# A change to a kernel

A Trainium2 kernel in raw Bass. Each change is traced through the code before it is run; then its result is given, and at the end why.

## The inputs

From the reference program:

~~~python
D_MODEL = 1024
BATCH = 1
SEQ = 512
DEPTH = 1
MEM_LEN = 256
CONV_WIDTH = D_MODEL // 2
CONV_K = 3
ATT_HEADS = 8
HEAD_DIM = 64
ATT_WIDTH = ATT_HEADS * HEAD_DIM
KV_GROUPS = 2
Q_PER_KV = ATT_HEADS // KV_GROUPS
KV_WIDTH = KV_GROUPS * HEAD_DIM
MIX_WIDTH = CONV_WIDTH + ATT_WIDTH
CMP_BLOCK = 32
CMP_STRIDE = 16
CMP_HIDDEN = 256
SLC_BLOCK = 64
N_SELECT = 16
WINDOW = 512
Q_BLOCK = 128
ROPE_THETA = 10000.0
X_HEADS = 4
X_HEAD_DIM = D_MODEL // X_HEADS
D_FF = -(-8 * D_MODEL // (3 * 256)) * 256
EPS = 1e-6
FORCE = 1e4
W_IN_COLS = 3 * CONV_WIDTH + ATT_WIDTH + 6 * KV_WIDTH + 3 * ATT_HEADS
DEPTH_2 = 2
N_HEADS = 16
N_KV_HEADS = 2
GROUP = N_HEADS // N_KV_HEADS
ROT_DIM = HEAD_DIM // 4
ROPE_THETA_2 = 500000.0
WINDOW_2 = 128
BLOCK = 128
CONV_CH = D_MODEL // 2
CONV_WIDTH_2 = 31
D_FF_2 = -(-(8 * D_MODEL) // (3 * 256)) * 256
Q_W = N_HEADS * HEAD_DIM
KV_W = N_KV_HEADS * HEAD_DIM
IN_W = Q_W + 2 * KV_W + 2 * CONV_CH + 2 * D_MODEL
_drawn_inputs = setup_inputs
def setup_inputs(seed=0):
    out = dict(first_inputs(seed))
    for name, value in second_inputs(seed + 1).items():
        if name != "x":
            out[name + "_2"] = value
    return out
def setup_inputs(seed=0):
    import zlib
    import numpy as np
    out = dict(_drawn_inputs(seed))
    spreads = {}
    factors = {'pe_kc': 4.572,
     'norm_mix_2': 8.0,
     'q_norm_2': 8.0,
     'k_norm_2': 8.0,
     'sinks_2': 8.0,
     'conv_b_2': 5.647,
     'conv_ln_g_2': 8.0,
     'conv_ln_b_2': 8.0,
     'norm_ffn_2': 4.779}
    for name, (base, spread) in spreads.items():
        noise = np.random.default_rng([zlib.crc32(name.encode()), seed]).standard_normal(out[name].shape)
        drawn = base * np.exp(spread * noise) if base else spread * noise
        out[name] = __import__('jax').numpy.asarray(drawn.astype(out[name].dtype))
    for name, factor in factors.items():
        out[name] = (out[name] * factor).astype(out[name].dtype)
    return out
~~~

## The kernel

This version passes the check below. Parts that the changes do not touch are left out, as marked.

~~~python
from contextlib import ExitStack
import concourse.bass as bass
from concourse import mybir
import numpy as np
F32 = mybir.dt.float32
# ... lines 6 to 11 stand in the diff
P = 128
T = 512
D = 1024
DT = D // P
# ... lines 16 to 19 left out
HD = 64
EPS = 1e-6
LAYERS = 2
NCMP = (T - 32) // 16 + 1
WINDOWS = 2 * NCMP
TAPS = 31
PAD = TAPS - 1
HT = T // 2
NEG = -1e30
# ... lines 29 to 56 left out
        self.n0, self.slot, self.n, self.round = n0, n0 % SLOTS, n0, n0 // SLOTS
        self.first = n0 < SLOTS and turn is None
# ... lines 59 to 64 left out
def build(nc, w, x, mem, pos, pack, tables, cmask, w2, wg, rope2, out):
    ctx = ExitStack()
    with ctx:
        def sem(name):
            return ctx.enter_context(nc.semaphore(name))
        where = [(nc.sbuf_base + 63) // 64 * 64]
        def place(name, shape, dt=F32, cursor=where):
            size = int(np.prod(shape[1:])) * (2 if dt == BF16 else 4)
            t = nc.alloc_sbuf_tensor_at(name, shape, dt, offset=cursor[0])
            cursor[0] += (size + 31) // 32 * 32
            assert cursor[0] <= nc.sbuf_usable_end, (name, cursor[0])
            return t
        gains = place("gains", [P, PACK_W])
        ident = place("ident", [P, P])
        ones = place("ones", [P, P])
        ident_b = place("ident_b", [P, P], BF16)
        mask_b = place("mask_b", [P, 2 * P], BF16)
# ... lines 82 to 86 left out
        neg_sink = place("neg_sink", [P, LAYERS, 16])
        small = place("small", [P, 64])
        jcol = place("jcol", [P, 64])
        where[0] = (where[0] + 127) // 128 * 128
# ... lines 91 to 99 left out
        acc = place("acc", [P, T])
# ... lines 101 to 132 left out
        kc2 = place("kc2", [HD, 2, NCMP], F32, a)
        kcm = place("kcm", [P, 2, 32], F32, a)
# ... lines 135 to 167 left out
        sg_at = a[0]
        sga = place("sga", [P, DT, T], F32, a)
# ... lines 170 to 186 stand in the diff
            c = _cols[name][0] + k
            if layer is None:
                return gains[:, c:c + 1]
            return gains[:, bass.ds(layer * LAYER_W + c, 1)]
        def ki(t, slot):
            return t[:, slot, :].rearrange("p (k c) -> p k c", k=8)
        raw_in = [sem(f"raw_in{s}") for s in range(SLOTS)]
        hi_ready, lo_ready, unit_done = sem("hi_ready"), sem("lo_ready"), sem("unit_done")
        x_in = [sem(f"x_in{k}") for k in range(5)]
        first_in, second_in, ident_in = sem("first_in"), sem("second_in"), sem("ident_in")
        first_gains_in, first_hi, first_lo = sem("first_gains_in"), sem("first_hi"), sem("first_lo")
        gains_in, out_done = sem("gains_in"), sem("out_done")
        const_ready, mask_ready = sem("const_ready"), sem("mask_ready")
        sq_ready, acc_ready, stat_done, std_ready, inv_ready, row_done, r_ready = (sem(n) for n in (
            "sq_ready", "acc_ready", "stat_done", "std_ready", "inv_ready", "row_done", "r_ready"))
        mem_hi, mem_lo = sem("mem_hi"), sem("mem_lo")
        pre_hi, pre_lo, h_ready, t_ready, y_ready = (sem(n) for n in (
            "pre_hi", "pre_lo", "h_ready", "t_ready", "y_ready"))
        NORM_MIX, NORM_MEM, NORM_MIXP, NORM_X, NORM_XP, NORM_F, NORM_FP, NORM_L = range(8)
        half_done = sem("half_done")
# ... lines 207 to 225 left out
        def split_hi(act, u):
            act.wait_ge(raw_in[u.slot], (u.round + 1) * 16)
            if not u.first:
                act.wait_ge(unit_done, u.n - 2)
            act.activation(w_hi[:, u.slot, :], w_raw[:, u.slot, :], ACT.Copy).then_inc(hi_ready, 1)
# ... lines 231 to 316 left out
        def products(pe, u, m, k, kx_, pair, start, stop, hi, lo, width=T, chunks=8, to=None, at=0):
# ... lines 318 to 369 left out
        def third_unit(pe, u, norm, before=0):
# ... lines 371 to 425 left out
        def ffn_up_act(act, first, call, layer, ahead=False):
# ... lines 427 to 438 left out
        def ffn_up_dve(dve, first, norm, call, layer, ahead=False):
# ... lines 440 to 516 left out
        def _(sp):
# ... lines 518 to 521 left out
            sp.dma_start(ident[:, :], tables[:, 0:P]).then_inc(ident_in, 16)
# ... lines 523 to 525 left out
            sp.dma_start(pos_i[:, :], pos.to_broadcast([P, T])).then_inc(first_in, 16)
# ... lines 527 to 539 left out
            for k in range(DT):
                sp.wait_ge(h_ready, H_LAYERS + 16 * LAYERS - DT + k + 1)
                sp.dma_start(out[:, k, :], h[:, k, :]).then_inc(out_done, 16)
            sp.wait_ge(out_done, 16 * DT)
        q_ready, kv_ready, vtok_ready, gate_step, gate_ready = (sem(n) for n in (
            "q_ready", "kv_ready", "vtok_ready", "gate_step", "gate_ready"))
        square_r_ready, fill_half, fill_out, hi_half, lo_half = (sem(n) for n in (
            "square_r_ready", "fill_half", "fill_out", "hi_half", "lo_half"))
        setup_step, sin_ready = sem("setup_step"), sem("sin_ready")
        GATE_SPLIT, SINKS_NEGATED = 9, 10
        rot_done, rope_cos, rope_sin, rope_done, kx_ready = (sem(n) for n in (
# ... lines 551 to 558 stand in the diff
        j_s, j_max, j_neg, j_exp, j_rec, j_w, j_t, j_pta, j_ptd, j_pv, j_o = (sem("job_" + n) for n in (
            "scores", "max", "neg", "exp", "recip", "weight", "turned", "turned_copied_act",
            "turned_copied_dve", "pv", "out"))
        ao_sq, ao_std, ao_inv, ao_n, ao_t = (sem("attn_norm_" + n) for n in ("squares", "std", "inv", "scaled", "turned"))
        JOBS = QB * 8
        root_step, ROOT_STEPS = sem("root_step"), 3
        csq_added = sem("conv_squares_added")
        root_cols = [jcol[:, c:c + QB] for c in (10, 26, 42)]
        def inverse_root(pool):
            x_, y_, t_ = root_cols
            for n in range(ROOT_STEPS):
# ... lines 570 to 574 left out
                pool.tensor_scalar(t_, t_, -0.5, 1.5, ALU.mult, ALU.add).then_inc(root_step, 1)
# ... lines 576 to 645 left out
        def mixer1_pe(pe):
# ... lines 647 to 736 left out
            mm.then_inc(kc_step, 1)
            gated_chunks(3)
            pe.wait_ge(kc_step, 2)
            pe.matmul(bank[0:HD, 5, 0:2 * NCMP], perm[0:HD, 0:HD], kc2[:, :, :].rearrange("p g c -> p (g c)"),
                      start=True, stop=True).then_inc(kc_step, 1)
# ... lines 742 to 748 left out
            def compressed_values():
                pe.wait_ge(hc_ready, 2)
                pe.wait_ge(fill_out, 4)
                for g in range(2):
                    for m in range(2):
                        mm = pe.matmul(bank[0:NCMP, 6, g * HD:(g + 1) * HD], hc[:, 1, m, g * NCMP:(g + 1) * NCMP],
                                       w2_s[:, 1, m, :], start=(m == 0), stop=(m == 1))
# ... lines 756 to 762 stand in the diff
                if i == 1:
                    pe.wait_ge(hc_ready, 2)
# ... lines 765 to 769 left out
                for m in range(4):
                    for e in range(2):
                        mm = pe.matmul(bank[:, b0 + e, m * 32:(m + 1) * 32], qT[HD * e:HD * e + HD, m, i * P:(i + 1) * P],
                                       kcm[HD * e:HD * e + HD, m // 2, :], start=False, stop=(m == 3))
                mm.then_inc(j_s, 1)
            def c_turn(i):
# ... lines 776 to 778 left out
                for e in range(2):
                    c0 = (2 * (i % 2) + e) * P
                    mm = pe.transpose(bank[:, 4, c0:c0 + P], e_c[:, i % 2, e * P:(e + 1) * P], ident[:, :])
                mm.then_inc(j_t, 1)
            def c_values(i):
                pe.wait_ge(j_pta, i + 1)
                if i == 0:
                    pe.wait_ge(vblk_ready, 4)
# ... lines 787 to 792 left out
            def scores(j):
# ... lines 794 to 807 left out
            def turn(j):
# ... lines 809 to 815 left out
                for e in range(2):
                    for k in range(i + 1):
                        b_, c0 = (4 + e, k * P) if wide(j) else (4, (2 * e + k) * P)
                        mm = pe.transpose(bank[:, b_, c0:c0 + P], prob[:, j % 2, e, k * P:(k + 1) * P], ident[:, :])
                mm.then_inc(j_t, 1)
            def values(j):
# ... lines 822 to 826 left out
                for e in range(2):
                    c0 = (j % 2) * 2 * HD + e * HD
# ... lines 829 to 896 left out
        def mixer1_act(act):
# ... lines 898 to 936 left out
            act.activation(ident_b[:, :], ident[:, :], ACT.Copy).then_inc(mask_ready, 1)
            act.activation(mask_b[:, :], stage[:, 0:2 * P], ACT.Copy).then_inc(mask_ready, 1)
# ... lines 939 to 983 left out
                act.activation(hc[:, kv, :, :].rearrange("p m c -> p (m c)"), bank[:, 2 * kv + 1, 0:2 * WINDOWS], ACT.Copy).then_inc(hc_ready, 1)
            hidden(0)
# ... lines 986 to 993 stand in the diff
            act.wait_ge(vc_done, 1)
            act.wait_ge(const_ready, 3)
            for m in range(4):
                act.activation(vblk[m * 32:m * 32 + NCMP, m * HD:(m + 1) * HD], bank[0:NCMP, 6, (m // 2) * HD:(m // 2 + 1) * HD],
                               ACT.Copy).then_inc(vblk_ready, 1)
# ... lines 999 to 1001 left out
            def c_copy(i):
# ... lines 1003 to 1005 left out
                c0 = 2 * (i % 2) * P
                act.activation(pt_c[:, i % 2, :], bank[:, 4, c0:c0 + 2 * P], ACT.Copy).then_inc(j_pta, 1)
# ... lines 1008 to 1077 left out
        def jsm(j, a_, e=None):
            c = 16 * (j % 4) + a_
            return jcol[:, c:c + 2] if e is None else jcol[:, c + e:c + e + 1]
        def mixer1_dve(dve):
# ... lines 1082 to 1129 left out
            for kv in range(2):
                pe_col = gains[:, _cols["pe_v" if kv else "pe_k"][0]:][:, 0:16]
                dve.tensor_tensor(xf[:, kv, :, :], xf[:, kv, :, :], pe_col.unsqueeze(2).to_broadcast([P, 16, WINDOWS]), ALU.add).then_inc(xf_pe, 1)
# ... lines 1133 to 1137 left out
            def gated_out(f):
# ... lines 1139 to 1145 left out
                elif f < 8:
                    dve.wait_ge(square_r_ready, 1)
                    dve.tensor_tensor(z[:, m, :], src, acc[:, :], ALU.mult).then_inc(fill_out, 1)
# ... lines 1149 to 1171 left out
            dve.wait_ge(kc_step, 3)
            rot = bank[0:HD, 5, 0:2 * NCMP].rearrange("p (g c) -> p g c", g=2)
            dve.tensor_tensor(rot, rot, sinT[0:HD, ends].unsqueeze(1).to_broadcast([HD, 2, NCMP]), ALU.mult).then_inc(kc_rope, 1)
            dve.tensor_tensor(kc2[:, :, :], kc2[:, :, :], cosT[0:HD, ends].unsqueeze(1).to_broadcast([HD, 2, NCMP]), ALU.mult).then_inc(kc_rope, 1)
            dve.wait_ge(kc_rope, 2)
# ... lines 1177 to 1183 stand in the diff
            split_lo(dve, Unit(11))
            split_lo(dve, Unit(12))
            def csm(i, a_):
                return small[:, 32 * (i % 2) + a_:32 * (i % 2) + a_ + 8]
            def c_softmax(i):
# ... lines 1189 to 1197 left out
                dve.tensor_tensor(e_c[:, i % 2, :].rearrange("p (e m c) -> p e m c", e=2, m=4), s,
                                  v(csm(i, 8)).unsqueeze(3).to_broadcast([P, 2, 4, 32]), ALU.add).then_inc(c_sub, 1)
            def c_weights(i):
                dve.wait_ge(j_exp, i + 1)
                dve.tensor_reduce(csm(i, 16), e_c[:, i % 2, :].rearrange("p (h c) -> p h c", c=32), AX, ALU.add).then_inc(c_sum, 1)
# ... lines 1203 to 1231 left out
            def combine(j):
# ... lines 1233 to 1239 left out
                for e in range(2):
# ... lines 1241 to 1245 left out
                    c0 = (j % 2) * 2 * HD + e * HD
# ... lines 1247 to 1314 left out
        def xsm(j, a_, e=None):
            c = 8 * (j % 4) + a_
            return small[:, c:c + 2] if e is None else small[:, c + e:c + e + 1]
        def cross_pe(pe):
# ... lines 1319 to 1330 left out
            def scores(j):
# ... lines 1332 to 1472 left out
        def out_evac_act(act, first, n, y, units_, y_gain=None):
# ... lines 1474 to 1588 left out
        def cross_dve(dve):
# ... lines 1590 to 1623 left out
            def combine(j):
# ... lines 1625 to 1630 left out
                dve.tensor_tensor(xo[:, j % 2, :].rearrange("p (e d) -> p e d", e=2), bank[:, 4 + j % 2, :].rearrange("p (e d) -> p e d", e=2),
                                  xsm(j, 6).unsqueeze(2).to_broadcast([P, 2, MEM]), ALU.mult).then_inc(j_o, 1)
# ... lines 1633 to 1657 left out
            ffn_up_dve(dve, U_GU, NORM_F, 0, None, True)
            for j in range(11):
# ... lines 1660 to 1667 stand in the diff
        q_tabs = sem("l_q_tables")
# ... lines 1669 to 1676 stand in the diff
        FIRST_TAPS, JOB_TAPS = 3, [3, 2]
# ... lines 1678 to 1684 stand in the diff
        FILL_AT = {1: 6, 2: 2, 3: 1, 5: 4, 6: 4, 7: 2, 9: 3, 10: 2, 12: 3, 14: 6, 15: 5, 16: 3, 17: 4, 18: 4, 19: 2,
                   20: 3, 21: 2, 22: 1, 23: 2, 24: 2, 25: 2, 26: 1, 27: 2, 28: 2, 29: 3, 30: 3, 31: 1}
# ... lines 1687 to 1690 left out
        assert _n == len(FILL_TILES)
        AT_SUM, AT_MEAN, AT_SS, AT_STD, AT_INV, AT_ROWS, AT_SILU, AT_HI, AT_LO = 3, 3, 7, 7, 9, 13, 14, 15, 15
# ... lines 1693 to 1703 stand in the diff
            return 8 if r == 0 else r - 1
        def block_of(j):
            return (j // 8 + 1) % QB
        def query_factor(j, e=None):
            c = (j % 8 * QB + block_of(j)) * 2
            return rcol_head[:, c:c + 2] if e is None else rcol_head[:, c + e:c + e + 1]
        def pairs(p):
            return [t for t in (2 * p, 2 * p + 1) if t < 9]
        def asm(j, a_, e=None):
            c = 16 * (j % 4) + a_
            return small[:, c:c + 2] if e is None else small[:, c + e:c + e + 1]
        def layer_pe(pe, L):
# ... lines 1716 to 1732 left out
            def rotate(r):
                if r == 0:
                    pe.wait_ge(q_n, L + 1)
                elif r == 1:
                    pe.wait_ge(q_tabs, L * 2 + 2)
                    pe.wait_ge(l_v, L * 4 + 4)
                else:
                    pe.wait_ge(q_rope, L * 9 + r - 1)
# ... lines 1741 to 1748 left out
            for n in range(3, V_FILL):
# ... lines 1750 to 1753 left out
                mm = linear_tile(pe, u, 0)
                if n == ROPE_UNITS[0]:
# ... lines 1756 to 1765 stand in the diff
                if n in ROPE_UNITS:
                    for r in pairs(n - ROPE_UNITS[0]):
                        rotate(r)
            at = [0]
            def fill_chunks(count):
                for f, k in FILL_TILES[at[0]:at[0] + count]:
                    if k == 0:
                        if f == 0:
                            pe.wait_ge(l_g, L * 16 + 6)
                        elif f == 1:
                            pe.wait_ge(q_rope, L * 9 + 8)
# ... lines 1777 to 1805 left out
            def scores(j):
                i, tile, g = block_of(j), j % 8, j % 8 // 4
# ... lines 1808 to 1810 left out
                if j < 8:
                    pe.wait_ge(q_rope, L * 9 + j + 2)
                if j >= 2:
                    pe.wait_ge(A["max"], (L * LJ + j - 1) * 2)
                c0, k0 = (P, 0) if i == 0 else (0, (i - 1) * P)
                for e in range(2):
                    keys = key_rows(lq[:, 8, :], lkx[:, :], e, g)[:, k0:(i + 1) * P]
# ... lines 1818 to 1835 stand in the diff
                    pe.wait_ge(A["gated"], L * LJ + j)
# ... lines 1837 to 1843 stand in the diff
                    pe.wait_ge(mg_lo, L * 8 + k + 1)
                    for j, m in places:
                        u = Unit(base + V_OUT + j, L)
                        mm = products(pe, u, m, k, k, u.slot, k == 0, k == 7, o_hi, o_lo)
                return mm
            fill_chunks(FILL_FIRST)
            for t in range(STEPS):
                if t < LJ:
                    scores(t)
                if t == 1:
                    rotate(8)
                if 0 <= t - LAG_T < LJ:
                    turn(t - LAG_T)
                fill_chunks(FILL_AT.get(t, 0))
                if t == AT_ROWS:
                    pe.wait_ge(cinv_ready, L + 2)
# ... lines 1860 to 1866 stand in the diff
                if 0 <= t - LAG_V < LJ:
                    values(t - LAG_V)
                if t == AT_SUM:
                    pe.wait_ge(l_tap, L * 4 * TAPS + 4 * TAPS)
# ... lines 1871 to 1885 left out
        def layer_act(act, L):
# ... lines 1887 to 1889 left out
            act.dma_start(tab2[:, :], rope2).then_inc(ident_in, 16)
# ... lines 1891 to 1899 left out
            def key_wide():
                act.wait_ge(q_inv, L * 2 + 1)
                c = 8 * QB * 2
                act.activation(lwide[:, :].rearrange("p (c d) -> p c d", d=HD),
                               rcol_head[:, c:c + QB * 2].unsqueeze(2).to_broadcast([P, QB * 2, HD]), ACT.Copy).then_inc(q_std, 1)
            for n in range(V_FILL):
                u = Unit(base + n, L)
                if n < V_Q and n % 2:
                    for m in range(2):
                        k, src = 2 * (n // 2) + m, bank[:, 2 * u.slot + m, :]
                        act.wait_ge(l_ugs, L * 4 + k + 1)
# ... lines 1911 to 1917 stand in the diff
                    act.wait_ge(q_ss, L * 9 + 9)
                    nq = 8 * QB * 2
# ... lines 1920 to 1924 left out
                if V_Q <= n <= V_KV:
                    for t in pairs(n - V_Q):
                        act.wait_ge(l_q, L * 9 + t + 1)
                        if t >= 2:
# ... lines 1929 to 1935 stand in the diff
                if n == V_GA:
                    key_wide()
                    gates(n)
                if n == 2:
                    act.wait_ge(ident_in, TABLES_BEFORE + L * 16 + 16)
                    act.activation(cos_q[:, :], cos2, ACT.Copy, scale=col("q_norm", 0, L)).then_inc(q_tabs, 1)
                    act.activation(perm_q[:, :], perm2, ACT.Copy, scale=col("q_norm", 0, L)).then_inc(q_tabs, 1)
                if n == ROPE_UNITS[0] + 2:
                    act.wait_ge(q_rope, L * 9 + 1)
# ... lines 1945 to 1963 stand in the diff
                act.activation(o_hi[:, k, :], sgb[:, k, :], ACT.Copy, scale=0.5).then_inc(mg_hi, 1)
            for t in range(STEPS):
                if 0 <= t - LAG_T < LJ:
                    copy_turned(t - LAG_T)
                if t < LJ:
# ... lines 1969 to 2011 left out
        def layer_dve(dve, L):
# ... lines 2013 to 2019 left out
            def taps(count):
                for s in range(done[0], done[0] + count):
                    half, tap = divmod(s // 2, TAPS)
                    m = 2 * half + s % 2
                    src, wt = la[:, m, tap:tap + T], col("taps", m * TAPS + tap, L)
                    if tap == 0:
                        dve.wait_ge(l_a, L * 4 + m + 1)
                        dve.wait_ge(pad_ready, L + 1)
                        dve.tensor_scalar(cy[:, m, :], src, wt, col("conv_b", m, L), ALU.mult, ALU.add).then_inc(l_tap, 1)
                    else:
                        dve.wait_ge(l_tap, L * 4 * TAPS + s - 1)
                        dve.scalar_tensor_tensor(out=cy[:, m, :], in0=src, scalar=wt, in1=cy[:, m, :],
                                                 op0=ALU.mult, op1=ALU.add).then_inc(l_tap, 1)
# ... lines 2033 to 2037 left out
            def roped(p):
                for r in pairs(p):
# ... lines 2040 to 2044 left out
                    dve.tensor_tensor(lq[:, rope_at(r), :], lcos[:, r % 2, 0:T], rot, ALU.add).then_inc(q_rope, 1)
            for n in range(V_FILL):
                u = Unit(base + n, L)
                dve.wait_ge(unit_done, u.n + 1)
                for m in range(2):
                    src = bank[:, 2 * u.slot + m, :]
                    if n < V_Q and n % 2 == 0:
                        dve.scalar_tensor_tensor(out=la[:, n + m, PAD:PAD + T], in0=src, scalar=0.5, in1=rbc[:, :],
                                                 op0=ALU.mult, op1=ALU.mult).then_inc(l_u, 1)
                    elif n < V_Q:
                        dve.tensor_tensor(src, src, rbc[:, :], ALU.mult).then_inc(l_ugs, 1)
                    elif n <= V_KV:
                        if n < V_KV or m == 0:
                            dve.tensor_tensor(lq[:, 2 * (n - V_Q) + m, :], src, rbc[:, :], ALU.mult).then_inc(l_q, 1)
                    else:
                        dve.tensor_tensor(src, src, rbc[:, :], ALU.mult).then_inc(l_gs, 1)
                if n < V_Q and n % 2:
                    for m in range(2):
                        k = 2 * (n // 2) + m
                        dst = la[:, k, PAD:PAD + T]
                        dve.wait_ge(l_sig, L * 4 + k + 1)
                        dve.wait_ge(l_u, L * 4 + k + 1)
                        dve.scalar_tensor_tensor(out=dst, in0=bank[:, 2 * u.slot + m, :], scalar=1.0, in1=dst,
                                                 op0=ALU.add, op1=ALU.mult).then_inc(l_a, 1)
                if n == V_KV + 1:
                    dve.wait_ge(q_std, L * 3 + 2)
                    dve.reciprocal(rcol_head[:, :], rcol_head[:, :]).then_inc(q_inv, 1)
                    dve.wait_ge(q_inv, L * 2 + 1)
                    dve.tensor_scalar(rcol_head[:, 0:8 * QB * 2], rcol_head[:, 0:8 * QB * 2], -1.0, None, ALU.mult).then_inc(q_inv, 1)
# ... lines 2074 to 2079 left out
                if n + 1 == ROPE_UNITS[0]:
                    key_normed()
# ... lines 2082 to 2103 stand in the diff
                dve.wait_ge(A["pv"], L * LJ + j + 1)
                if j == 0:
                    dve.wait_ge(l_g, L * 16 + 8)
                dve.scalar_tensor_tensor(out=dst, in0=dst, scalar=1.0, in1=bank[:, 6, 0:P], op0=ALU.add, op1=ALU.mult).then_inc(A["gated"], 1)
            def conv_gated(k):
# ... lines 2109 to 2113 left out
                dve.scalar_tensor_tensor(out=sgb[:, k, :], in0=sgb[:, k, :], scalar=1.0, in1=bank[:, FILL_BANK[6 + k], :],
                                         op0=ALU.add, op1=ALU.mult).then_inc(co_ready, 1)
# ... lines 2116 to 2120 left out
            for t in range(STEPS):
# ... lines 2122 to 2124 left out
                if t == STEPS - 1:
                    dve.wait_ge(A["gated"], L * LJ + LJ)
                    dve.wait_ge(mg_sum, L * 8 + 7)
                    dve.wait_ge(co_ready, L * 8 + 8)
                    dve.tensor_tensor(sgb[:, 7, :], sgb[:, 7, :], sga[:, 7, :], ALU.add).then_inc(mg_sum, 1)
# ... lines 2130 to 2147 left out
                if t == AT_MEAN:
                    dve.wait_ge(ln_sum, L + 1)
                    dve.tensor_scalar(acc[:, :], bank[:, 5, :], 1.0 / 512, None, ALU.mult).then_inc(ln_mu, 1)
                for m in CENTRE_AT.get(t, ()):
                    dve.wait_ge(ln_mu, L + 1)
                    dve.tensor_tensor(cy[:, m, :], cy[:, m, :], acc[:, :], ALU.subtract).then_inc(ln_c, 1)
# ... lines 2154 to 2216 left out
        def _(pool):
# ... lines 2218 to 2227 left out
            pool.tensor_tensor(acc[:, :], rbc[:, :], rbc[:, :], ALU.mult).then_inc(square_r_ready, 1)
# ... lines 2229 to 2231 left out
            for m in range(1, 4):
# ... lines 2233 to 2235 left out
                pool.tensor_tensor(z[:, 0, :], z[:, 0, :], z[:, m, :], ALU.add).then_inc(csq_added, 1)
            inverse_root(pool)
            sum_squares(pool, NORM_MEM, MEM)
            for n in range(NORM_MIXP, NORM_L + 1):
                if n in (NORM_MIXP, NORM_XP, NORM_FP):
                    sum_result_squares(pool, n)
                else:
# ... lines 2243 to 2260 stand in the diff
                pool.tensor_tensor(sgb[:, k, :], sgb[:, k, :], sga[:, k, :], ALU.add).then_inc(mg_sum, 1)
            def sums_of_squares(L, which):
                for n in which:
                    a_, b_ = ((0, 1), (2, 3), (0, 2))[n]
                    pool.wait_ge(ln_sq, L * 4 + max(a_, b_) + 1)
                    if n == 2:
                        pool.wait_ge(ln_add, L * 3 + 2)
                    pool.tensor_tensor(conv_squares(a_), conv_squares(a_), conv_squares(b_), ALU.add).then_inc(ln_add, 1)
            for L in range(LAYERS):
# ... lines 2270 to 2272 left out
                for t in range(9):
                    if t == 0:
                        pool.wait_ge(q_n, L + 1)
                    if t == 1:
                        pool.wait_ge(q_tabs, L * 2 + 1)
# ... lines 2278 to 2297 stand in the diff
    k = weight.shape[0] // P
    part = weight[:, cols].reshape(k, P, len(cols)).transpose(1, 0, 2)
    out = []
    for c in range(0, k, rows):
        u = np.zeros((P, rows, UNIT // rows), np.float32)
# ... lines 2303 to 2320 left out
def rotation(half, width):
    m = np.zeros((P, P), np.float32)
    for head in range(0, P, HD):
        for i in range(half):
            m[head + half + i, head + i] = -1.0
            m[head + i, head + half + i] = 1.0
    return m
def kernel(**inputs):
# ... lines 2329 to 2355 left out
    inv = (np.float32(10000.0) ** (-np.arange(32, dtype=np.float32) / np.float32(32))).astype(np.float32)
# ... lines 2357 to 2364 left out
                 tiles(g["conv_ln_g_2"][l]), tiles(g["conv_ln_b_2"][l])]
    cols.append(np.zeros((P, DT), np.float32))
# ... lines 2367 to 2373 stand in the diff
        masks.append(np.tile(np.where(seen, 0, NEG), (1, 4)))
    cmask = np.ascontiguousarray(np.concatenate(masks, axis=1).astype(np.float32))
    tables = np.concatenate([np.eye(P, dtype=np.float32), rotation(32, HD)], axis=1)
    f2 = (np.float32(500000.0) ** (-np.arange(0, 16, 2, dtype=np.float32) / np.float32(16))).astype(np.float32)
    ang = (np.arange(T, dtype=np.float32)[None, :] * f2[:, None]).astype(np.float32).astype(np.float64)
# ... lines 2379 to 2385 stand in the diff
        "w": w, "x": feature_major(g["x"][0]), "mem": feature_major(g["mem"][0]), "pos": g["positions"].astype(np.int32),
        "pack": pack, "tables": tables, "cmask": cmask, "w2": np.ascontiguousarray(w2), "wg": np.ascontiguousarray(wg),
        "rope2": np.ascontiguousarray(rope2),
    }
    nc = bacc.Bacc("TRN2", target_bir_lowering=False, num_devices=1, dynamic_dma_scratch_size=1024)
    aps = {n: nc.dram_tensor(n + "_d", a.shape, mybir.dt.from_np(a.dtype), kind="ExternalInput").ap() for n, a in arrays.items()}
    out = nc.dram_tensor("out_d", (P, DT * T), F32, kind="ExternalOutput").ap()
    build(nc, out=out.rearrange("p (k t) -> p k t", k=DT), **aps)
    res = run_bass_kernel_spmd(nc, [{n + "_d": a for n, a in arrays.items()}], core_ids=[0])
    y = res.results[0]["out_d"].reshape(P, DT, T).transpose(2, 1, 0).reshape(1, T, D)
    return np.ascontiguousarray(y)
~~~

## The check

Each version is built for the chip and then run in the instruction-level simulator with its race detector on. The run must end, and the outputs must be finite and agree with the reference within bounds. A version can fail by a data race, a semaphore race, a deadlock, NaN or inf, wrong values, a read of memory that it has not written, or a refusal by the build. The simulator fills memory that was never written with NaN and refuses most reads of bytes that still belong to an earlier tile.

## Change 1, to the kernel above

~~~diff
--- before.py
+++ after.py
@@ -6,6 +6,7 @@
 F32R = mybir.dt.float32r
 BF16 = mybir.dt.bfloat16
 I32 = mybir.dt.int32
+U16 = mybir.dt.uint16
 ALU = mybir.AluOpType
 ACT = mybir.ActivationFunctionType
 AX = mybir.AxisListType.X
@@ -170,17 +171,19 @@
         sgb = place("sgb", [P, DT, T], F32, a)
         o_hi = nc.alloc_sbuf_tensor_at("o_hi", [P, DT, T], F32R, offset=sg_at)
         o_lo = nc.alloc_sbuf_tensor_at("o_lo", [P, DT, T], F32R, offset=sg_at + DT * T * 4)
-        tab2 = place("tab2", [P, 2 * T + 2 * P], F32, a)
+        tab2 = place("tab2", [P, 2 * T + 4 * P], F32, a)
         cos2, sin2 = tab2[:, 0:T], tab2[:, T:2 * T]
-        perm2, heads2 = tab2[:, 2 * T:2 * T + P], tab2[:, 2 * T + P:]
+        perm2, heads2 = tab2[:, 2 * T:2 * T + P], tab2[:, 2 * T + P:2 * T + 2 * P]
+        band2 = tab2[:, 2 * T + 2 * P:].rearrange("p (c t) -> p c t", c=2)
         cos_q, perm_q = place("cos_q", [P, T], F32, a), place("perm_q", [P, P], F32, a)
         b = [a[0]]
         lsq = place("lsq", [P, 2, T + 4], F32, b)
         lcos = place("lcos", [P, 2, T + 4], F32, b)
         lwide = place("lwide", [P, QB * P], F32, b)
         b = [a[0]]
-        lprob = place("lprob", [P, 4, 2, 2 * P + 2], F32, b)
-        lprobT = place("lprobT", [P, 2, 4, P], F32, b)
+        lprob = place("lprob", [P, 4, 2, P + 1], F32, b)
+        lprobT = place("lprobT", [P, 2, 2, P], F32, b)
+        lband = place("lband", [P, 2, 2, 2, P], F32, b)
         bank = ctx.enter_context(nc.psum_tensor("bank", [P, 8, T], F32))
         STAT, AUX = 6, 7
         def col(name, k=0, layer=None):
@@ -551,8 +554,8 @@
             "rot_done", "rope_cos", "rope_sin", "rope_done", "kx_ready"))
         xf_ready, xc_hi_ready, xc_lo_ready, xf_pe, hid_ready, hid_turned, hc_ready = (sem(n) for n in (
             "xf_ready", "xc_hi_ready", "xc_lo_ready", "xf_pe", "hid_ready", "hid_turned", "hc_ready"))
-        kc_step, vc_done, kc_rope, kcm_ready, kcm_dup, vblk_ready = (
-            sem(n) for n in ("kc_step", "vc_done", "kc_rope", "kcm_ready", "kcm_dup", "vblk_ready"))
+        kc_step, vc_done, kc_rope, kcm_step, vblk_ready = (
+            sem(n) for n in ("kc_step", "vc_done", "kc_rope", "kcm_step", "vblk_ready"))
         conv_step, csq_ready, cstat_done, cstd_ready, cinv_ready, crow_done, cn_ready, mix_hi, mix_lo = (sem(n) for n in (
             "conv_step", "csq_ready", "cstat_done", "cstd_ready", "cinv_ready", "crow_done", "cn_ready", "mix_hi", "mix_lo"))
         c_sub, c_sum, c_w = sem("cmp_sub"), sem("cmp_sum"), sem("cmp_weight")
@@ -756,7 +759,7 @@
                 mm.then_inc(vc_done, 1)
             def c_scores(i):
                 if i == 0:
-                    pe.wait_ge(kcm_dup, 1)
+                    pe.wait_ge(kcm_step, 2)
                     pe.wait_ge(rope_done, 6)
                     pe.wait_ge(hid_ready, 2)
                     pe.wait_ge(mask_ready, 3)
@@ -986,8 +989,8 @@
             act.wait_ge(kc_step, 1)
             act.activation(kc2[:, :, :].rearrange("p g c -> p (g c)"), bank[0:HD, 4, 0:2 * NCMP], ACT.Copy).then_inc(kc_step, 1)
             split_hi(act, Unit(10))
-            act.wait_ge(kcm_ready, 1)
-            act.activation(kcm[HD:P, :, :], kcm[0:HD, :, :], ACT.Copy).then_inc(kcm_dup, 1)
+            act.wait_ge(kcm_step, 1)
+            act.activation(kcm[HD:P, :, :], kcm[0:HD, :, :], ACT.Copy).then_inc(kcm_step, 1)
             for n in (11, 12):
                 split_hi(act, Unit(n))
             hidden(1)
@@ -1177,7 +1180,7 @@
             dve.tensor_tensor(kc2[:, :, :], kc2[:, :, :], rot, ALU.add).then_inc(kc_rope, 1)
             dve.wait_ge(kc_rope, 3)
             dve.wait_ge(const_ready, 3)
-            dve.tensor_copy(kcm[0:HD, :, 0:NCMP], kc2[:, :, :]).then_inc(kcm_ready, 1)
+            dve.tensor_copy(kcm[0:HD, :, 0:NCMP], kc2[:, :, :]).then_inc(kcm_step, 1)
             gated_out(2)
             split_lo(dve, Unit(10))
             gated_out(3)
@@ -1660,8 +1663,8 @@
                 split_lo(dve, Unit(U_DN + j + 3))
             post_norm_halves(dve, 2, NORM_FP, y_ffn, 3, "norm_mix", Unit(U_L + 2))
         TABLES_BEFORE, pad_ready = 96, sem("pad_ready")
-        l_u, l_ugs, l_sig, l_a, l_tap, l_q, l_vt, l_v_turned, l_v = (sem("l_" + n) for n in (
-            "u", "ug_scaled", "sigmoid", "a", "tap", "q", "v_raw", "v_turned", "v"))
+        l_u, l_ugs, l_sig, l_a, l_tap, l_q, l_v_step, l_v = (sem("l_" + n) for n in (
+            "u", "ug_scaled", "sigmoid", "a", "tap", "q", "v_step", "v"))
         q_sq, q_ss, q_std, q_inv, q_row, q_n, q_rot, q_cos, q_sin, q_rope, l_kx = (sem("l_" + n) for n in (
             "q_sq", "q_ss", "q_std", "q_inv", "q_row", "q_n", "q_rot", "q_cos", "q_sin", "q_rope", "kx"))
         l_gs, l_g = sem("l_gates_scaled"), sem("l_gates")
@@ -1669,8 +1672,8 @@
         ln_sum, ln_mu, ln_c, ln_sq, ln_add, ln_n, ln_y, ln_hi, ln_lo = (sem("ln_" + n) for n in (
             "sum", "mu", "centred", "squares", "squares_added", "normed", "silu", "hi", "lo"))
         co_done, co_ready, mg_sum, mg_hi, mg_lo = (sem("l_" + n) for n in ("co_done", "co_ready", "mg_sum", "mg_hi", "mg_lo"))
-        A = {n: sem("a_" + n) for n in ("scores", "max", "exp", "rec", "scaled", "turned", "turned_copied",
-                                        "pv", "gated")}
+        A = {n: sem("a_" + n) for n in ("scores", "packed", "max", "exp", "rec", "scaled", "turned", "turned_copied",
+                                        "banded", "pv", "gated")}
         sink_in = sem("a_sink_in")
         LJ = QB * 8
         UNIT_TAPS = {2: 9, 3: 9, 4: 13, 5: 13, 6: 13, 7: 13, 8: 11, 9: 9, 10: 9, 11: 9, 12: 8}
@@ -1678,7 +1681,7 @@
         assert sum(UNIT_TAPS.values()) + FIRST_TAPS + sum(JOB_TAPS) == 4 * TAPS
         V_FILL = 14
         ROPE_UNITS = range(10, 15)
-        LAG_T, LAG_V = 3, 4
+        LAG_T, LAG_V = 3, 5
         FILL_BANK = (5, 7, 5, 7, 7, 5) + (7, 5) * 4
         FILL_TILES = [(f, k) for f in range(6) for k in range(8)] + [(f, k) for f in range(6, 14) for k in range(4)]
         FILL_FIRST = 5
@@ -1693,11 +1696,11 @@
         CENTRE_AT, SQ_AT, NORM_AT, LO_AT = ({t: (0, 1), t + 1: (2, 3)} for t in (3, 3, AT_ROWS, AT_LO))
         L_SPLIT_AT = {3: (16, 0), 4: (16, 1), 5: (17, 0), 8: (17, 1), 16: (18, 0), 17: (18, 1), 18: (19, 0), 21: (19, 1),
                       25: (20, 0), 28: (20, 1), 33: (21, 0), 34: (21, 1)}
-        MERGE_HI_AT, MERGE_LO_AT = 29, 30
-        OUT_AT = {32: (0,), 33: (1,), 34: (2,), 35: (3,)}
+        MERGE_HI_AT, MERGE_LO_AT = 30, 31
+        OUT_AT = {33: (0,), 34: (1,), 35: (2,), 36: (3,)}
         STEPS = LJ + LAG_V
         def prob_at(j):
-            return (0, 1, 3, 2)[j % 4]
+            return j % 4
         def score_bank(j):
             return 2 if j % 2 == 0 else 0
         def rope_at(r):
@@ -1756,10 +1759,10 @@
                     key_head_rows()
                 linear_tile(pe, u, 1).then_inc(unit_done, 1)
                 if n == V_KV + 1:
-                    pe.wait_ge(l_vt, L + 1)
+                    pe.wait_ge(l_v_step, L * 2 + 1)
                     for b_ in range(QB):
                         mm = pe.transpose(bank[:, AUX, b_ * P:(b_ + 1) * P], acc[:, b_ * P:(b_ + 1) * P], ident[:, :])
-                    mm.then_inc(l_v_turned, 1)
+                    mm.then_inc(l_v_step, 1)
                 if V_Q < n <= V_Q + 5:
                     for t in pairs(n - V_Q - 1):
                         head_columns(t)
@@ -1818,18 +1821,17 @@
                     pe.matmul(bank[:, score_bank(j) + e, c0:2 * P], lq[HD * e:HD * e + HD, tile, i * P:(i + 1) * P], keys,
                               start=True, stop=True).then_inc(A["scores"], 1)
             def turn(j):
-                first = 1 if block_of(j) == 0 else 0
                 pe.wait_ge(A["scaled"], L * LJ + j + 1)
-                if j:
-                    pe.wait_ge(A["turned_copied"], L * LJ + j)
+                if j >= 2:
+                    pe.wait_ge(A["turned_copied"], L * LJ + j - 1)
                 for e in range(2):
-                    for c in range(first, 2):
-                        mm = pe.transpose(bank[:, 4, (2 * e + c) * P:(2 * e + c + 1) * P], lprob[:, prob_at(j), e, c * P:(c + 1) * P], ident[:, :])
+                    c0 = (2 * (j % 2) + e) * P
+                    mm = pe.transpose(bank[:, 4, c0:c0 + P], lprob[:, prob_at(j), e, 0:P], ident[:, :])
                 mm.then_inc(A["turned"], 1)
             def values(j):
                 i, g = block_of(j), j % 8 // 4
                 first = 1 if i == 0 else 0
-                pe.wait_ge(A["turned_copied"], L * LJ + j + 1)
+                pe.wait_ge(A["banded"], L * LJ + j + 1)
                 if j == 0:
                     pe.wait_ge(q_rope, L * 9 + 9)
                 else:
@@ -1837,7 +1839,7 @@
                 for c in range(first, 2):
                     for e in range(2):
                         mm = pe.matmul(bank[HD * e:HD * e + HD, 6, 0:P], lv[:, i - 1 + c, g * HD:(g + 1) * HD],
-                                       lprobT[:, j % 2, 2 * e + c, :], start=(c == first), stop=(c == 1))
+                                       lband[:, j % 2, c, e, :], start=(c == first), stop=(c == 1))
                 mm.then_inc(A["pv"], 1)
             def out_products(places, ks):
                 for k in ks:
@@ -1860,7 +1862,7 @@
                     pe.wait_ge(l_gs, L * 16 + 13)
                     spread(pe, bank[:, 5, :], rcol_ln).then_inc(crow_done, 1)
                 if t in OUT_AT:
-                    if t == LJ:
+                    if t == min(OUT_AT):
                         pe.wait_ge(lo_ready, Unit(base + V_OUT + 1, L).n + 1)
                         pe.wait_ge(co_ready, L * 8 + 8)
                     out_products(((1, 1), (0, 0), (0, 1)), OUT_AT[t])
@@ -1911,7 +1913,7 @@
                         act.activation(src, src, ACT.Tanh, scale=0.5).then_inc(l_sig, 1)
                 if n == V_KV:
                     act.wait_ge(unit_done, u.n + 1)
-                    act.activation(acc[:, :], bank[:, 2 * u.slot + 1, :], ACT.Copy).then_inc(l_vt, 1)
+                    act.activation(acc[:, :], bank[:, 2 * u.slot + 1, :], ACT.Copy).then_inc(l_v_step, 1)
                 if n > V_GA:
                     gates(n)
                 if n == V_GA:
@@ -1929,7 +1931,7 @@
                             act.wait_ge(q_ss, L * 9 + t - 1)
                         act.activation(lsq[:, t % 2, 0:T], lq[:, t, :], ACT.Square).then_inc(q_sq, 1)
                 if n == V_KV + 1:
-                    act.wait_ge(l_v_turned, L + 1)
+                    act.wait_ge(l_v_step, L * 2 + 2)
                     for b_ in range(QB):
                         act.activation(lv[:, b_, :], bank[:, AUX, b_ * P:(b_ + 1) * P], ACT.Copy,
                                        scale=rcol[:, b_:b_ + 1]).then_inc(l_v, 1)
@@ -1945,19 +1947,19 @@
                     act.activation(lkx[0:HD, :], lq[HD:P, 8, :], ACT.Copy).then_inc(l_kx, 1)
                     act.activation(lkx[HD:P, :], lq[0:HD, 8, :], ACT.Copy).then_inc(l_kx, 1)
             def exps(j):
-                c0 = P if block_of(j) == 0 else 0
                 act.wait_ge(sink_in, L * LJ + j + 1)
                 for e in range(2):
                     act.wait_ge(A["max"], (L * LJ + j) * 2 + e + 1)
-                    row = lprob[:, prob_at(j), e, c0:2 * P + 1]
+                    row = lprob[:, prob_at(j), e, :]
                     act.activation(row, row, ACT.Exp, bias=asm(j, 0, e), scale=-1.0, accum_out=asm(j, 4, e)).then_inc(A["exp"], 1)
             def copy_turned(j):
                 act.wait_ge(A["turned"], L * LJ + j + 1)
+                if j == 0:
+                    act.wait_ge(q_rope, L * 9 + 9)
                 if j >= 2:
-                    act.wait_ge(A["pv"], L * LJ + j - 1)
-                first = 1 if block_of(j) == 0 else 0
-                act.activation(lprobT[:, j % 2, :, :].rearrange("p (e c) t -> p e c t", e=2)[:, :, first:, :],
-                               bank[:, 4, :].rearrange("p (e c t) -> p e c t", e=2, c=2)[:, :, first:, :], ACT.Copy)\
+                    act.wait_ge(A["banded"], L * LJ + j - 1)
+                c0 = j % 2 * 2 * P
+                act.activation(lprobT[:, j % 2, :, :].rearrange("p e t -> p (e t)"), bank[:, 4, c0:c0 + 2 * P], ACT.Copy)\
                    .then_inc(A["turned_copied"], 1)
             def merged_hi(k):
                 act.wait_ge(mg_sum, L * 8 + k + 1)
@@ -2082,22 +2084,29 @@
                 taps(UNIT_TAPS.get(n, 0) - before)
             def softmax(j, o):
                 j, o = j if j < LJ else None, o if 0 <= o < LJ else None
-                if j is not None:
-                    c0 = P if block_of(j) == 0 else 0
-                    if j == 0:
-                        dve.wait_ge(q_inv, L * 2 + 2)
-                    if j in (2, 3):
-                        dve.wait_ge(q_rope, L * 9 + j + 6)
-                    if j >= 4:
-                        dve.wait_ge(A["turned"], L * LJ + j - 3)
-                    for e in range(2):
-                        c = 2 * (j % 8) + e
-                        dve.wait_ge(A["scores"], (L * LJ + j) * 2 + e + 1)
-                        dve.tensor_tensor_reduce(lprob[:, prob_at(j), e, c0:2 * P], bank[:, score_bank(j) + e, c0:2 * P], mask_b[:, c0:2 * P],
-                                                 query_factor(j, e), neg_sink[:, L, c:c + 1], ALU.add, ALU.min, asm(j, 0, e)).then_inc(A["max"], 1)
+                first = j is not None and block_of(j) == 0
+                if j is not None and not first:
+                    pair = bank[:, score_bank(j):score_bank(j) + 2, :]
+                    dve.wait_ge(A["scores"], (L * LJ + j + 1) * 2)
+                    dve.copy_predicated(pair[:, :, P:2 * P], mask_b[:, P:2 * P].bitcast(U16).unsqueeze(1).to_broadcast([P, 2, P]),
+                                        pair[:, :, 0:P]).then_inc(A["packed"], 1)
                 if o is not None:
                     dve.wait_ge(A["exp"], (L * LJ + o + 1) * 2)
                     dve.reciprocal(asm(o, 12), asm(o, 4)).then_inc(A["rec"], 1)
+                if j is not None:
+                    if j == 0:
+                        dve.wait_ge(q_inv, L * 2 + 2)
+                    if j >= 4:
+                        dve.wait_ge(A["turned"], L * LJ + j - 3)
+                    if not first:
+                        dve.wait_ge(A["packed"], L * 24 + j + 1)
+                    for e in range(2):
+                        c = 2 * (j % 8) + e
+                        if first:
+                            dve.wait_ge(A["scores"], (L * LJ + j) * 2 + e + 1)
+                        dve.tensor_tensor_reduce(lprob[:, prob_at(j), e, 0:P], bank[:, score_bank(j) + e, P:2 * P],
+                                                 mask_b[:, P:2 * P] if first else mask_b[:, 0:P],
+                                                 query_factor(j, e), neg_sink[:, L, c:c + 1], ALU.add, ALU.min, asm(j, 0, e)).then_inc(A["max"], 1)
             def gated(j):
                 i, tile = block_of(j), j % 8
                 dst = sga[:, tile, i * P:(i + 1) * P]
@@ -2243,18 +2252,25 @@
                     sum_squares(pool, n)
             ones_pad = ones[:, 0:PAD].unsqueeze(1).to_broadcast([P, 4, PAD])
             def sink_column(L, j):
-                if j in (2, 3):
-                    pool.wait_ge(q_rope, L * 9 + j + 6)
                 if j >= 4:
                     pool.wait_ge(A["exp"], (L * LJ + j - 3) * 2)
                 sinks = neg_sink[:, L, 2 * (j % 8):2 * (j % 8) + 2]
-                pool.tensor_copy(lprob[:, prob_at(j), :, 2 * P], sinks).then_inc(sink_in, 1)
+                pool.tensor_copy(lprob[:, prob_at(j), :, P], sinks).then_inc(sink_in, 1)
             def scaled(L, j):
-                c0 = P if block_of(j) == 0 else 0
-                row = lprob[:, prob_at(j), :, c0:2 * P]
+                row = lprob[:, prob_at(j), :, 0:P]
                 pool.wait_ge(A["exp"], (L * LJ + j + 1) * 2)
                 pool.wait_ge(A["rec"], L * LJ + j + 1)
-                pool.tensor_tensor(row, row, asm(j, 12).unsqueeze(2).to_broadcast([P, 2, 2 * P - c0]), ALU.mult).then_inc(A["scaled"], 1)
+                pool.tensor_tensor(row, row, asm(j, 12).unsqueeze(2).to_broadcast([P, 2, P]), ALU.mult).then_inc(A["scaled"], 1)
+            def banded(L, j):
+                first = 1 if block_of(j) == 0 else 0
+                shape = [P, 2 - first, 2, P]
+                pool.wait_ge(A["turned_copied"], L * LJ + j + 1)
+                if j == 0:
+                    pool.wait_ge(q_rope, L * 9 + 9)
+                if j >= 2:
+                    pool.wait_ge(A["pv"], L * LJ + j - 1)
+                pool.tensor_tensor(lband[:, j % 2, first:, :, :], lprobT[:, j % 2, :, :].unsqueeze(1).to_broadcast(shape),
+                                   band2[:, first:, :].unsqueeze(2).to_broadcast(shape), ALU.mult).then_inc(A["banded"], 1)
             def merged(L, k):
                 pool.wait_ge(A["gated"], L * LJ + 3 * 8 + k + 1)
                 pool.wait_ge(co_ready, L * 8 + k + 1)
@@ -2278,20 +2294,20 @@
                     if t >= 2:
                         pool.wait_ge(q_rope, L * 9 + t - 1)
                     pool.tensor_tensor(lcos[:, t % 2, 0:T], lq[:, rope_at(t), :], cos_q[:, :] if t else cos2, ALU.mult).then_inc(q_cos, 1)
-                for j in range(LJ + 1):
-                    if j == 0:
+                for t in range(STEPS):
+                    if t == 0:
                         pool.wait_ge(setup_step, SINKS_NEGATED)
                         pool.wait_ge(q_ss, L * 9 + 9)
-                    if j < LJ:
-                        sink_column(L, j)
-                    if j in (6, 7):
-                        sums_of_squares(L, (0,) if j == 6 else (1, 2))
-                    if j > 0:
-                        scaled(L, j - 1)
-                    if j > 28:
-                        merged(L, j - 29)
-                for k in range(LJ - 28, DT - 1):
-                    merged(L, k)
+                    if t < LJ:
+                        sink_column(L, t)
+                    if t in (6, 7):
+                        sums_of_squares(L, (0,) if t == 6 else (1, 2))
+                    if 0 <= t - 1 < LJ:
+                        scaled(L, t - 1)
+                    if 0 <= t - LAG_T < LJ:
+                        banded(L, t - LAG_T)
+                    if MERGE_HI_AT <= t:
+                        merged(L, t - MERGE_HI_AT)
                 for n in (1, 2) if L + 1 < LAYERS else (1,):
                     sum_squares(pool, L * 2 + NORM_L + n)
 def unit_pack(weight, cols, rows=8):
@@ -2367,7 +2383,7 @@
     pack = np.ascontiguousarray(np.concatenate(cols, axis=1).astype(np.float32))
     assert pack.shape == (P, PACK_W)
     r, s = np.arange(P)[:, None], np.arange(P)[None, :]
-    masks = [np.where(s > r, 0, NEG), np.where(s <= r, 0, NEG)]
+    masks = [np.zeros((P, P)), np.where(s <= r, 0, NEG)]
     for b in range(QB):
         j = np.arange(32)[None, :]
         seen = (j < NCMP) & (16 * j + 31 <= b * P + r)
@@ -2379,7 +2395,7 @@
     cos_h, sin_h = np.ones((HD, T)), np.zeros((HD, T))
     cos_h[0:8], cos_h[8:16], sin_h[0:8], sin_h[8:16] = np.cos(ang), np.cos(ang), np.sin(ang), np.sin(ang)
     heads = np.kron(np.eye(2), np.ones((HD, HD)))
-    rope2 = np.concatenate([np.tile(cos_h, (2, 1)), np.tile(sin_h, (2, 1)), rotation(8, HD), heads], axis=1).astype(np.float32)
+    rope2 = np.concatenate([np.tile(cos_h, (2, 1)), np.tile(sin_h, (2, 1)), rotation(8, HD), heads, r > s, r <= s], axis=1).astype(np.float32)
     w2 = np.stack([g["w2_kc"], g["w2_vc"]]).reshape(2, 2, P, HD).transpose(2, 0, 1, 3).reshape(P, -1)
     wg = win[:, kvb + 768:].reshape(8, P, 24).transpose(1, 0, 2).reshape(P, -1)
     arrays = {
~~~

### Trace

1. Hunks in order.
 - Adds `U16`.
 - `tab2` gains 2P columns. `band2` is new, `lprob` becomes [P,4,2,P+1], `lprobT` [P,2,2,P], and `lband` [P,2,2,2,P] is new.
 - `kcm_ready`/`kcm_dup` merge into `kcm_step`; `l_vt`/`l_v_turned` merge into `l_v_step`.
 - Semaphores `packed` and `banded` are added.
 - `LAG_V` goes 4→5; the merge steps and `OUT_AT` move by one; `prob_at` becomes j % 4.
 - `turn` uses alternating halves of bank 4; `values` reads `lband`; `exps` and `copy_turned` are reshaped.
 - `softmax` adds `copy_predicated` on the score banks and takes the reciprocal earlier.
 - Pool gets `banded` and a loop over `STEPS`. The host mask and `rope2` change.

2. Merged semaphores. `kcm_step`: DVE raises it to 1, ACT waits for 1 and raises it to 2, PE waits for 2. ACT's increment cannot meet its own wait. `l_v_step` in L=0: ACT 1, PE waits 1 and gives 2, ACT waits 2. In L=1: 3, then 4. ACT's increment to 3 follows its wait for 2, so the order is fixed.

3. Space behind cursor a. The old overlay needed 8256+4096=12352 bytes. The new one needs 4128+2048+4096=10272, and the other overlay 4128+4128+2048=10304. With 1024 more for `tab2` the end is at 11328, below 12352. What other phases keep in these bytes is in left-out lines, but the whole range was already used by this layer.

4. Aliasing, offsets from b.
 - `lsq` 0–4128, `lcos` 4128–8256 (slot 1 from 6192), `lwide` 8256–10304.
 - `lprob` slots of 1032 bytes end at 4128, exactly on `lsq`. `lprobT` is 4128–6176, `lband` 6176–10272.

 Are the removed `q_rope` waits for j in (2, 3) missed? They guarded slots lying on `lcos`. All slots now lie on `lsq`, whose PE reads end with `q_ss` 9. Pool waits `q_ss` L*9+9 before the first sink write. DVE waits `q_inv` L*2+2, which follows ACT's `q_ss` wait. `lprobT` lies on `lcos` slot 0, and `copy_turned(0)` waits `q_rope` L*9+9. `lband` lies on `lcos` slot 1 and `lwide`, and Pool waits the same count plus `turned_copied`, which follows the earlier PE row reads. Each new overlap has its wait.

5. `copy_predicated`. The mask is `mask_b[:, P:2P]`, zero where s<=r and bf16 -1e30 (nonzero bits) where s>r. Where nonzero, the previous block's score in columns 0:P replaces the one in P:2P. A query r then has previous keys s>r and current keys s<=r, exactly the 128-key window. The added mask is `mask_b[:, 0:P]`, now zeros. Operands: fp32 PSUM output, fp32 PSUM data, SBUF mask. The Trainium skill allows one PSUM tensor input and 4-byte PSUM writes by VectorE, and both hold. The regions do not overlap. Whether the builder takes a 16-bit mask with fp32 data the Trainium skill does not say.

6. Its order. DVE waits scores (L*LJ+j+1)*2, both heads. j=0 in L=0 waits 2, j=23 waits 48. `block_of` is 1,2,3 for j 0–23 and 0 for j 24–31, so `packed` rises 24 per layer and the wait L*24+j+1 is exact. PE rewrites these banks at j+2 only after `max` of j. At block 0 PE writes columns P:2P only, and the `first` branch reads only those, with the causal mask.

7. `lprob` reuse. Row j=4 uses slot 0: DVE waits `turned` 1, the sink write waits `exp` 2. The sink column is P, and exp covers 0..P. `scaled` covers 0:P, so the next sink write does not touch it.

8. `turn` and `copy_turned`. j=0 uses columns 0:256 of bank 4, j=1 256:512, j=2 0:256 after `turned_copied` 1; j=31 waits 30. The copy reads the same c0 and fills e=0, e=1. ACT reuses `lprobT` at j=2 after `banded` 1. Bytes are guarded.

9. Can PE write one half of bank 4 while ACT reads the other? Nothing orders `turn(j+1)` after `copy_turned(j)`. The Trainium skill's PSUM page says a collision is by bank and quadrant, disjoint columns included. So it is possible. `turn(j+1)` needs a separate Pool `scaled` and comes a PE step later, after scores and usually fill work, while the ACT copy follows `turn(j)` directly. The first mixer's `c_turn`/`c_copy` have the same alternating halves, with their waits left out. The overlap is unordered in bank terms but not in bytes; it remains a risk.

10. `banded`. Partition is the key, free is the query. `rope2` appends r > s (key>query, chunk 0, previous block) and r <= s (chunk 1, current block). Width is 2T+4P, matching `tab2`. Broadcast shapes are [P,2,2,P], or [P,1,2,P] at block 0. Multiplying splits the packed row correctly, and `values` reads `lband[.., c, e, :]`. j=2 waits `pv` 1, PE waits `banded` j+1. Both Pool operands are SBUF. The Pool product is cross-engine ordered: `scaled` → PE → ACT → Pool.

11. Deadlock at t. Pool's `banded(t-3)` needs ACT's copy at t and `pv(t-5)` from PE at t. PE's `values(t-5)` needs `banded(t-5)`, Pool step t-2. `turn(t-3)` needs `scaled(t-3)`, Pool step t-2. DVE now takes exp(t-1) before max(t), provided the left-out call gives o=t-1; ACT makes exp(t-1) from max(t-1), already issued. At t=3 `copy_turned(0)` needs `q_rope` 9. The PE part is `rotate(8)` at t=1, and no sink write waits for it any more. No cycle.

12. The tail. STEPS=37. Old `merged` gave k 0..3 and then 4..6; new t=30..36 gives k 0..6, seven either way, matching DVE's `mg_sum` wait of 7. `merged(0)` waits `gated` 25 (j=24), whose value product is at t=29. `merged(3)` at t=33 needs `co_ready` 4; fill tile 9 ends at count 64, reached at t=23. `banded(31)` at t=34 is thus not blocked. `OUT_AT` starts at 33 and `t == min(OUT_AT)` keeps its waits; k=0 needs `mg_lo` 1 from step 31.

13. Weighing. The riskiest new accesses are bank 4's two halves and `lband` over `lcos`/`lwide`. The latter is closed by `q_rope` L*9+9. The former is closed in bytes by `turned_copied` L*LJ+j-1, with bank-level overlap only possible. The packing arithmetic, counts and tail agree. The forecast is a pass, with the bank conflict or an operand refusal as the residue.

Verdict before the run: it passes the check (chance of passing: 80 in 100).

### Result

The version failed with a data race.

~~~text
PsumBankConflict: PSUM bank conflict (core 0): Activation READ(bank) and the earlier PE WRITE(bank) both use PSUM bank 4, partitions 0-31, and nothing orders them: the earlier instruction is PE instruction #5178 and engine Activation is only synchronized with PE instructions through #5167.
Prior Instruction I-5257 :  PE Matmult out=[dt.float32@bank_set+2432:[[4096, 128], [1, 128]]] in=[dt.float32@ident_50_set:[[128, 128], [1, 128]], dt.float32@lprob_138_set+387:[[1032, 128], [1, 128]]] start_tensor_calc=True stop_tensor_calc=True is_transpose=True tile_size=(128, 128) tile_position=(0, 0)  update:S[a_turned]++1
Current Instruction I-10318 : ACT Activation wait:S[l_q_rope]>=9 out=[dt.float32@lprobT_139_set:[[512, 128], [1, 256]]] in=[dt.float32@bank_set+2048:[[4096, 128], [1, 256]], 0, 1, 0] func=ActivationFunctionType.Copy  update:S[a_turned_copied]++1
~~~

## Trying a fix

Step 9 found it: the PE write at `bank` offset 2432 from `lprob` offset 387 is `turn(1)`, and the Activation read at 2048 is `copy_turned(0)`, both in bank 4. The new `j - 1` wait set it off; `turn(j)` must follow `copy_turned(j - 1)`.

~~~diff
--- before.py
+++ after.py
@@ -1823,6 +1823,6 @@
             def turn(j):
                 pe.wait_ge(A["scaled"], L * LJ + j + 1)
-                if j >= 2:
-                    pe.wait_ge(A["turned_copied"], L * LJ + j - 1)
+                if j:
+                    pe.wait_ge(A["turned_copied"], L * LJ + j)
                 for e in range(2):
                     c0 = (2 * (j % 2) + e) * P
~~~

Every write of bank 4 by `turn(j)` now follows the read by `copy_turned(j - 1)`, whichever half either uses. The new risk is a cycle: at PE step t the wait needs ACT step t-1, which needs `banded(t-6)` from Pool step t-3 and `pv` from PE step t-3, all earlier. Counts and space are unchanged. What remains is a fault later in the run, past the reported one, likely in lines left out. Chance of passing: 85 in 100.

The patched version passed the check.

The pass confirms the cause and the cure: `turn(1)` now waits for copy 0, though the patched version was not run on a chip. The patch puts back the two lines that the change had removed. `turn(0)` needs no such wait: in layer 0 no copy precedes it, and in layer 1 PE has already waited for `banded` of job 31, which follows that job's copy. The patch gives up the overlap of `turn(j + 1)` with `copy_turned(j)`; the alternating halves stay but no longer serve that overlap. No other printed place needs mending.

## Why change 1 failed

The rule, stated by the message and by the Trainium skill's PSUM page: accesses from two engines to one PSUM bank and partition quadrant must be ordered, even on disjoint columns. Before the change `if j:` with `L * LJ + j` made each `turn` after the first wait for the preceding copy.

A chip is exposed too. The skill page reports an error notification and mostly wrong data for the reader when such accesses overlap.

The trace in hindsight. Step 9 reached the place and the rule, "Nothing orders `turn(j+1)` after `copy_turned(j)`", then set it aside on timing: "the ACT copy follows `turn(j)` directly". That is false for j=0. The change adds `act.wait_ge(q_rope, L * 9 + 9)` before that copy, which can hold it back while `turn(1)` itself waits only for `scaled` 2. A later place in PE's program is not a semaphore order in any case.

The likeness to `c_turn`/`c_copy` proved nothing, since their waits are omitted. The removed lines `if j:` and `L * LJ + j` showed what had kept PE and ACT apart in bank 4 in the passing kernel.

Step 13 then ranked a missing order as "only possible" and forecast a pass, although the check rejects unordered bank use. Step 8's "Bytes are guarded" is true but answers a narrower question. The counts of steps 6, 8 and 12 hold on recounting.

The operand refusal left open in steps 5 and 13 did not occur; the patched version has the same `copy_predicated`.

To carry over. When a change double-buffers inside one PSUM bank and relaxes a wait by one job, check that any two accesses by different engines that share the bank and a partition quadrant are semaphore-ordered; disjoint columns and likely timing give no order.
